# A change to a kernel

A Trainium2 kernel in raw Bass. Each change is traced through the code before it is run; then its result is given, and at the end why.

## The inputs

From the reference program:

~~~python
D_MODEL = 1024
BATCH = 1
SEQ = 256
DEPTH = 1
N_BRANCH = 4
BRANCH_W = D_MODEL // 2
DN_HEADS = 4
DN_DK = BRANCH_W // DN_HEADS
DN_DV = BRANCH_W // DN_HEADS
DN_CHUNK = 64
CONV_W = 4
GM_GROUPS = 4
GM_CH = BRANCH_W // GM_GROUPS
GM_CHUNK = 128
SW_HEADS = 8
SW_KV_HEADS = 2
SW_HD = BRANCH_W // SW_HEADS
SW_WINDOW = 128
SW_BLOCK = 128
MEM_LEN = 256
XM_HEADS = 4
XM_HD = BRANCH_W // XM_HEADS
EPS = 1e-6
NEG_INF = -1e30
IN_SPLITS = [
    3 * BRANCH_W,
    BRANCH_W,
    DN_HEADS,
    DN_HEADS,
    2 * BRANCH_W,
    BRANCH_W,
    SW_HEADS * SW_HD,
    SW_KV_HEADS * SW_HD,
    SW_KV_HEADS * SW_HD,
    BRANCH_W,
    XM_HEADS * XM_HD,
    BRANCH_W,
    N_BRANCH * D_MODEL,
]
D_IN = sum(IN_SPLITS)
DEPTH_2 = 2
N_MIXERS = 2
RMS_EPS = 1e-6
FFN_HIDDEN = 2816
Q_BLOCK = 128
NEG = -1e30
MLA_HEADS = 16
MLA_Q_LORA = 384
MLA_KV_LORA = 256
MLA_NOPE = 64
MLA_ROPE = 32
MLA_V = 64
ROPE_THETA = 10000.0
NSA_HEADS = 16
NSA_GROUPS = 4
NSA_QK = 64
NSA_V = 64
def setup_inputs(seed=0):
    out = dict(first_inputs(seed))
    for name, value in second_inputs(seed + 1).items():
        if name != "x":
            out[name + "_2"] = value
    return out
def setup_inputs(seed=0):
    import zlib
    import numpy as np
    out = dict(_drawn_inputs(seed))
    spreads = {}
    factors = {'norm_mem': 5.956,
     'sinks': 6.086,
     'ffn_norm_a_2': 8.0,
     'mix_norm_2': 8.0,
     'ffn_norm_b_2': 8.0,
     'final_norm_2': 32.648,
     'mla_q_norm_2': 8.0,
     'mla_kv_norm_2': 8.0,
     'nsa_cmp_pos_k_2': 22.44,
     'nsa_cmp_pos_v_2': 30.912,
     'rel_bias_2': 4.884}
    for name, (base, spread) in spreads.items():
        noise = np.random.default_rng([zlib.crc32(name.encode()), seed]).standard_normal(out[name].shape)
        drawn = base * np.exp(spread * noise) if base else spread * noise
        out[name] = __import__('jax').numpy.asarray(drawn.astype(out[name].dtype))
    for name, factor in factors.items():
        out[name] = (out[name] * factor).astype(out[name].dtype)
    return out
~~~

## The kernel

This version passes the check below. Parts that the changes do not touch are left out, as marked.

~~~python
import numpy as np
from contextlib import ExitStack
import concourse.bass as bass
from concourse import mybir
F32 = mybir.dt.float32
F32R = mybir.dt.float32r
ALU = mybir.AluOpType
ACT = mybir.ActivationFunctionType
AX = mybir.AxisListType
P = 128
S = 256
TT = S // P
D = 1024
KC = D // P
TW = 2048
CW = TW // KC
# ... lines 17 to 24 left out
SW_H, SW_KV, SW_D, SW_WIN = 8, 2, 64, 128
XM_H = 4
MLA_H, MLA_QL, MLA_KVL, MLA_N, MLA_R, MLA_V = 16, 384, 256, 64, 32, 64
# ... lines 28 to 32 left out
PAIRS = TT * DN_H
# ... lines 34 to 36 left out
def plan():
    t = ["mk0", "mk1", "mv0", "mv1"]
    t += ["xmq0", "xmq1", "xmz0", "xmz1"]
    t += ["swq0", "swq1", "swkv", "swz0", "swz1"]
    t += ["gmv0", "gmv1", "gmu0", "gmu1", "gmz0", "gmz1"]
# ... lines 42 to 63 left out
GATE_AND_UP = {f"f{f}{part}{i}" for f in range(4) for part in "gu" for i in range(FT)}
USED = {"ba": KC * P, "ng": KC * P, "uq0": 1536, "uq1": 1536, "uq2": 1536}
# ... lines 66 to 90 left out
def constants():
# ... lines 92 to 94 left out
    def put(name, a):
        con[:, CON[name]:CON[name] + a.shape[1]] = a
    put("ident", (i == j) * 1.0)
    put("upto", (j <= i) * 1.0)
    put("ones", np.ones((P, P)))
    dist = P + j - np.arange(2 * P)[None, :]
    put("causal", np.where(dist >= 0, 0.0, NEG))
    put("window", np.where((dist >= 0) & (dist < SW_WIN), 0.0, NEG))
    put("rowok", (j + P * np.arange(TT)[None, :] >= CMP_L - 1) * 1.0)
    half = MLA_R // 2
    inv = np.float32(10000.0) ** (-np.arange(half, dtype=np.float32) * np.float32(2.0) / MLA_R)
    ang = np.arange(S, dtype=np.float32)[None, :] * inv[:, None].astype(np.float32)
    put("cos", np.tile(np.cos(ang), (8, 1)))
    put("sin", np.tile(np.concatenate([np.sin(ang), -np.sin(ang)]), (4, 1)))
# ... lines 109 to 121 left out
    return con, level.reshape(P, LEVELS * P), hot
def lay_out(a):
    def cols(w, c0, n=CW):
        k = w.shape[0] // P
        return w[:, c0:c0 + n].reshape(k, P, n).transpose(1, 0, 2).reshape(P, k * n)
    def narrow(w, c0, n):
        return cols(np.concatenate([w[:, c0:c0 + n], np.zeros((D, P - n), np.float32)], axis=1), 0, P)
# ... lines 129 to 142 left out
    def put(name, t):
        stream[TILE[name], :, :t.shape[1]] = t
    for j in range(2):
        rows = slice(512 * j, 512 * j + 512)
        put(f"mk{j}", cols(mkv, CW * j))
        put(f"mv{j}", cols(mkv[rows], BW, 512))
        for name, o in (("xmq", o_xq), ("swq", o_sq), ("gmu", o_uv), ("gmz", o_gz)):
            put(f"{name}{j}", cols(w_in, o + CW * j))
        for name, o in (("xmz", o_xz), ("swz", o_sz), ("gmv", o_uv + BW), ("dnz", o_z)):
            put(f"{name}{j}", cols(w_in[rows], o, 512))
    put("swkv", cols(w_in, o_sk))
    put("ba", narrow(w_in, o_b, 2 * DN_H))
    for j in range(6):
        put(f"dn{j}", cols(w_in, o_qkv + CW * j))
    for n in range(NBR):
        for h in range(2):
            for g in range(2):
                put(f"gate{n}{h}{g}", cols(w_in[512 * g:512 * g + 512], o_g + D * n + 512 * h, 512))
            put(f"up{n}{h}", cols(a["w_up"][0, n], 512 * h, 512))
    for j in range(4):
        for name, w in (("out", a["w_out"]), ("mlao", a["mla_w_o_2"]), ("nsao", a["nsa_w_o_2"])):
            put(f"{name}{j}", cols(w[0][512 * (j % 2):512 * (j % 2) + 512], 512 * (j // 2), 512))
        put(f"nq{j}", cols(win_n, CW * j))
    for f in range(4):
        ab, l = "ab"[f % 2], f // 2
        g, u, d = (a[f"ffn_{ab}_w_{x}_2"][l] for x in ("gate", "up", "down"))
        for i in range(FT):
            put(f"f{f}g{i}", cols(g, CW * i))
            put(f"f{f}u{i}", cols(u, CW * i))
            put(f"f{f}d{i}", cols(d[CW * i:CW * (i + 1)], 0, D))
    put("mlain0", cols(win_m, 0))
    put("mlain1", cols(win_m, CW))
    rope = win_m[:, 640:672]
    last = np.concatenate([win_m[:, 512:640], np.zeros((D, 64), np.float32), rope, rope[:, 16:],
                           rope[:, :16]], axis=1)
# ... lines 178 to 184 stand in the diff
    put("uk", cols(np.ascontiguousarray(kv[:, :, 0]).reshape(MLA_KVL, D), 0, D))
    put("uv", cols(np.ascontiguousarray(kv[:, :, 1]).reshape(MLA_KVL, D), 0, D))
    for n, name in enumerate(("nkc", "nvc", "nks", "nvs", "nkw", "nvw")):
        put(name, cols(win_n, D + CW * n))
    put("ng", narrow(win_n, 2560, 3 * NSA_H))
    vec = np.zeros((P, NVEC), np.float32)
    for name, v in (("pre", a["norm_pre"][0]), ("mem", a["norm_mem"][0]), ("fa0", a["ffn_norm_a_2"][0]),
                    ("fa1", a["ffn_norm_a_2"][1]), ("mx0", a["mix_norm_2"][0]), ("mx1", a["mix_norm_2"][1]),
                    ("fb0", a["ffn_norm_b_2"][0]), ("fb1", a["ffn_norm_b_2"][1]),
                    ("qn", a["mla_q_norm_2"][0]), ("kvn", a["mla_kv_norm_2"][0]),
                    ("conv", a["conv_w"][0])):
        v = v.reshape(-1, P).T
        vec[:, VEC[name]:VEC[name] + v.shape[1]] = v
    row = np.zeros((P, NROW), np.float32)
    for name, v in (("onorm", a["dn_norm"][0]), ("gmn", a["gm_norm"][0]), ("bs", a["spatial_b"][0].reshape(-1)),
                    ("dtb", np.tile(a["dt_bias"][0], TT)), ("alog", np.tile(a["a_log"][0], TT)),
                    ("sink", a["sinks"][0])):
# ... lines 202 to 204 left out
    tok = lambda v: v[0].reshape(TT, P, D).transpose(1, 0, 2)
    blk = lambda w: w[0].reshape(CMP_L // 2, P, P).transpose(1, 0, 2).reshape(P, TW)
    pos = lambda p: p[0].reshape(CMP_L // 2, P).T
    tbl = np.full((BUCKETS + 1, NSA_H), NEG, np.float32)
    tbl[:BUCKETS] = a["rel_bias_2"]
    arrays = {
        "stream": stream, "x": tok(a["x"]), "mem": tok(a["mem"]), "row": row, "con": con,
# ... lines 212 to 220 left out
def build(nc, A, out):
    ctx = ExitStack()
    with ctx:
# ... lines 224 to 261 left out
        up_ps = ctx.enter_context(nc.psum_tensor("ps6", [P, 1024], F32))
# ... lines 263 to 292 left out
        dn = carve(scr, [("cin", 3120), ("cact", 3072), ("tok", 3072), ("kb", 1024), ("rw", 512),
# ... lines 294 to 297 left out
        mlc = carve(late, [("rot", 512), ("kr", 512)], 1280)
        ml_turned = [r3(ml["y"][:, 1024 * n:1024 * n + 1024], 4) for n in range(2)]
# ... lines 300 to 339 left out
        def split_low_half(dve, t, half):
# ... lines 341 to 343 left out
            ins = nc.vector.tensor_tensor(low_of(t, c), raw[t % SLOTS][:, c], high_of(t, c).bitcast(F32),
# ... lines 345 to 351 left out
        class Chain:
            def __init__(self, eng, name):
                self.eng, self.sem, self.n = eng, s_(name), 0
            def mark(self, ins):
                ins.then_inc(self.sem, 1)
                self.n += 1
            def link(self, ins):
                self.mark(ins)
# ... lines 360 to 428 left out
        def updated(name, part=PARTS - 1):
            return PARTS * UPDATES.index(name) + part + 1
# ... lines 431 to 459 left out
        def pool_norm(pool, ch, name, tiles=range(TT)):
# ... lines 461 to 472 left out
        def pool_first_part(pool, ch, name, t, count):
            pool.wait_ge(squared, count)
            part = part_mean[name][:, 2 * t:2 * t + 1]
            ch.mark(nc.gpsimd.tensor_scalar(part, part, 1.0, EPS, ALU.mult, ALU.add))
# ... lines 477 to 515 left out
        def pe_late_turn(pe, name, t, chunks, part):
            pe.wait_ge(x_ready, updated(NORM_OF[name], part))
# ... lines 518 to 604 left out
        def pe_plain(pe, name, kind, after=None, acts=NT_):
# ... lines 606 to 620 left out
        HALVES = ["mv0", "gmv0", "out2", "mlao0", "mlao2", "nsao0", "nsao2"]
# ... lines 622 to 688 left out
        xm_v = [with_ones(xm["v"], t, XM_H, P) for t in range(TT)]
        sw_v_ = [with_ones(sw["v"], t, SW_KV, SW_D) for t in range(TT)]
        ml_v_ = [with_ones(v, 0, MLA_H, MLA_V) for v in (mls["v0"], ml["v1"])]
# ... lines 692 to 696 left out
        sw_qs, ns_qs = stacked(sw_queries, SW_H), stacked(ns_queries, NSA_H)
# ... lines 698 to 700 left out
        for h in range(XM_H):
            UNITS.append(dict(products=[(xm["q"][:, S * h:S * h + S], xm["k"][:, S * h:S * h + S])],
                              v=[v[:, h, :] for v in xm_v], d=P, causal=False, mask=None, scale=P ** -0.5))
        for h in range(SW_H):
            kv = h // (SW_H // SW_KV)
            UNITS.append(dict(products=[(sw_qs[:, h, :], k[:, kv, :]) for k in sw_ks],
                              v=[v[:, kv, :] for v in sw_v_], d=64, causal=True, mask=window, scale=SW_D ** -0.5))
        for h in range(MLA_H):
            UNITS.append(dict(products=[(r3(ml["q"], MLA_H)[:, h, :], r3(ml["k"], MLA_H)[:, h, :])],
# ... lines 710 to 717 left out
        XM0, SW0 = 0, XM_H
        MLA0 = SW0 + SW_H
        NSA0 = MLA0 + MLA_H
# ... lines 721 to 727 left out
        neg_sink = tiny(SW_H)
        def out_at(a):
            if a < SW0:
# ... lines 731 to 794 left out
        def pe_units(pe, first, n, lead, ready, fill=None, y=None):
# ... lines 796 to 814 left out
            def values(a):
                u = UNITS[a]
                pe.wait_ge(at_copied[a % 2], a // 2 + 1)
                if a >= SW0:
# ... lines 819 to 831 left out
            for a in range(first, first + n + 3):
                if a in (first + 2, first + 3):
                    lead(a - first - 2)
# ... lines 835 to 845 left out
                    values(a - 3)
                c, odd = divmod(a - (first + n - 2 * KC) - 7, 2)
                if y and odd == 0 and 0 <= c < KC - 2:
                    heads_here(pe, y, c)
                    pe_y(pe, y, c)
        def copy_probs(eng, a):
            w = cols_of(UNITS[a], 0).stop
            eng.wait_ge(at_turned, a + 1)
            if a >= 2:
                eng.wait_ge(at_out, a - 1)
            if a % 2 == 0:
                ins = nc.scalar.activation(at_p[0][:, 0:w], ps[2][:, 0:w], ACT.Copy)
# ... lines 858 to 864 stand in the diff
                if first <= a - 2 < first + n:
                    copy_probs(act, a - 2)
                if a < first + n:
                    u, b, r = UNITS[a], a % 3, a % RING
                    act.wait_ge(at_max, a + 1)
                    if a >= 3:
                        act.wait_ge(at_turned, a - 2)
                    if sinks:
                        if a >= first + RING:
                            act.wait_ge(at_read, 2 * ((a - RING) // 2) + 2)
                        at = TT * (a % 2)
                        nc.scalar.activation(at_sinkexp[a // 2 % 3][:, at:at + TT], at_nm[r], ACT.Exp,
                                             bias=row[:, ROW["sink"] + a - first:ROW["sink"] + a - first + 1])
                    src = at_s[b] if u["causal"] else ps[a % 2]
                    for t in (1, 0):
                        c = cols_of(u, t)
                        last = nc.scalar.activation(at_s[b][:, c], src[:, c], ACT.Exp,
# ... lines 882 to 887 stand in the diff
            for name in splits:
                act_step(act, name)
            if y:
                act_y(act, y, 3)
        def dve_scores(dve, ch, a, sinks):
            u, b, r = UNITS[a], a % 3, a % RING
            dve.wait_ge(at_scored, a + 1)
            if a >= 3:
                dve.wait_ge(at_turned, a - 2)
            if not u["causal"]:
                for t in (1, 0):
                    ch.mark(nc.vector.tensor_reduce(at_mx[r][:, t:t + 1], ps[a % 2][:, cols_of(u, t)], AX.X, ALU.max))
                return
            for t in (1, 0):
                c = cols_of(u, t)
                m = u["mask"] if t == 1 else u["mask"][:, P:2 * P]
                scale = q_negscale[:, t:t + 1] if u["scale"] is None else -u["scale"]
                most = neg_sink[:, a - SW0:a - SW0 + 1] if sinks else 3e38
                last = nc.vector.tensor_tensor_reduce(at_s[b][:, c], ps[a % 2][:, c], m, scale, most, ALU.add, ALU.min,
                                                      at_nm[r][:, t:t + 1])
            last.then_inc(at_max, 1)
        def dve_single_units(dve, ch, first, n, evac, lead, last_loads):
# ... lines 910 to 916 stand in the diff
                    dve.wait_ge(at_out, e + 1)
                    o, inv = out_at(e)[0], at_inv[e % 3]
                    ch.mark(nc.vector.reciprocal(inv[:, 0:TT], o[:, P:2 * (P + 1):P + 1]))
                if a < first + n:
                    dve_scores(dve, ch, a, False)
                ch.join()
                if a < first + n:
                    nc.vector.tensor_scalar(at_nm[a % RING], at_mx[a % RING], -UNITS[a]["scale"], None, ALU.mult)\
                        .then_inc(at_max, 1)
                if e >= first:
                    evac(e, o, inv).then_inc(at_read, 1)
        def dve_units(dve, ch, first, n, evac, lead, sinks=False, y=None, weigh=None, splits=()):
            for a in range(first, first + n + 5):
                if a in (first + 2, first + 3):
                    lead(a - first - 2)
                p, odd = divmod(a - 4, 2)
                ready = odd and first <= a - 4 < first + n
                if ready:
# ... lines 935 to 937 left out
                    if sinks:
                        ch.mark(nc.vector.tensor_tensor(by_unit(at_sums[p % 3]), sums, by_unit(at_sinkexp[p % 3]), ALU.add))
                    else:
                        ch.mark(nc.vector.reciprocal(by_unit(inv), sums))
                if a < first + n:
                    dve_scores(dve, ch, a, sinks)
                if ready and sinks:
                    ch.join()
                    ch.mark(nc.vector.reciprocal(inv, at_sums[p % 3]))
                elif ready and weigh:
                    ch.join()
                    ch.mark(weigh(p, inv))
# ... lines 950 to 955 left out
            for name in splits:
# ... lines 957 to 959 left out
        def bc(ap, n):
            return ap.unsqueeze(2).broadcast_to([ap.shape[0], ap.shape[1], n])
        def rep(ap, n):
            return ap.unsqueeze(1).broadcast_to([ap.shape[0], n, ap.shape[1]])
# ... lines 964 to 976 left out
        def act_step(act, name):
            if TILE[name] + 2 < NT:
                split_high(act, TILE[name] + 2)
# ... lines 980 to 989 left out
        d_beta, d_z, d_az, d_l, d_sp, d_ea, d_g, d_egc, d_dm, d_ekd = (tiny(PAIRS) for _ in range(10))
# ... lines 991 to 997 left out
        tok = dn["tok"].rearrange("p (t c d) -> p t c d", t=TT, c=12)
# ... lines 999 to 1010 left out
        (dn_conv, dn_act, dn_turn, dn_tok, dn_sum, dn_ready, dn_fm, dn_fa, dn_fd, dn_absz,
         dn_exps, dn_g, dn_gcs, dn_gcd, dn_egs, dn_diff, dn_ed, dn_kk, dn_la, dn_lm, dn_p, dn_pc, dn_y,
         dn_t, dn_u, dn_uc, dn_wc, dn_o0, dn_sc, dn_vnd, dn_osum, dn_out,
         dn_level, dn_tap0, dn_bas) = (
            s_("dn_" + n) for n in ("conv", "act", "turn", "tok", "sum", "ready", "fm", "fa", "fd",
# ... lines 1016 to 1021 left out
        kn_ = lambda t: [tok[:, t, 4 + h, :] for h in range(DN_H)]
        qn_ = lambda t: [tok[:, t, h, :] for h in range(DN_H)]
# ... lines 1024 to 1030 left out
        def xm_evac(a, o, inv):
            for t in range(TT):
                c = slice(P * (a - XM0), P * (a - XM0) + P)
# ... lines 1034 to 1064 left out
        def dve_low_keys(keys, n, src, part=slice(None)):
            for (own, to, k), (_, _, high_) in list(zip(key_parts(keys[1], n), key_parts(keys[0], n)))[part]:
# ... lines 1067 to 1366 left out
        first = [late[:, 2048:3072], dn["tok"][:, 0:1024]]
# ... lines 1368 to 1423 left out
        (ml_chigh, ml_sum, ml_ms, ml_rs, ml_diag, ml_spread, ml_rows, ml_kvm, ml_kvhigh, ml_kvlow, ml_kr,
         ml_krd, ml_qrd, ml_q, ml_qa, ml_qd, ml_ka, ml_kd, ml_va, ml_vd, ml_v) = (
            s_("ml_" + n) for n in ("chigh", "sum", "ms", "rs", "diag", "spread", "rows", "kvm", "kvhigh",
                                    "kvlow", "kr", "krd", "qrd", "q", "qa", "qd", "ka", "kd", "va", "vd", "v"))
# ... lines 1428 to 1440 left out
        MLA_SCALE = (MLA_N + MLA_R) ** -0.5
        mq, mk_ = r3(ml["q"], MLA_H), r3(ml["k"], MLA_H)
        mrot = r3(mlc["rot"], 2)
# ... lines 1444 to 1476 left out
        def _(sp):
            sp.dma_start(norm_src["mem"][:, 0, :], A["mem"][:, 0, :]).then_inc(mem_here[0], 16)
            sp.dma_start(norm_src["mem"][:, 1, :], A["mem"][:, 1, :]).then_inc(mem_here[1], 16)
            for b in range(4):
                c = slice(512 * b, 512 * b + 512)
                sp.dma_start(raw[0][:, c], A["stream"][0, :, c]).then_inc(raw_here[0] if b == 3 else first_here[b], 16)
            for b, here in enumerate((second_here, raw_here[1])):
                c = slice(1024 * b, 1024 * b + 1024)
                sp.dma_start(raw[1][:, c], A["stream"][1, :, c]).then_inc(here, 16)
            for t in range(2, SLOTS):
                sp.dma_start(raw[t][:], A["stream"][t]).then_inc(raw_here[t], 16)
            for t in range(SLOTS, 2 * SLOTS):
                sp.wait_ge(w_low, t - SLOTS + 1)
                sp.dma_start(raw[t % SLOTS][:], A["stream"][t]).then_inc(raw_here[t % SLOTS], 16)
                if t == SLOTS:
                    sp.dma_start(x[:, :, :], A["x"]).then_inc(x_here, 16)
                    sp.dma_start(con[:, CON["upto"]:NCON], A["con"][:, CON["upto"]:NCON]).then_inc(row_here, 16)
                    sp.dma_start(row[:], A["row"]).then_inc(row_here, 16)
            def sp_tiles(sp, first, end):
                with sp.Fori(first, end) as i:
                    for c in range(SLOTS):
                        tile = sp.snap(i * SLOTS + c)
                        sp.wait_ge(w_low, i * SLOTS + (c - SLOTS + 1))
                        sp.dma_start(raw[c][:], A["stream"][bass.ds(tile, 1)].rearrange("o p w -> (o p) w"))\
                            .then_inc(raw_here[c], 16)
# ... lines 1502 to 1521 stand in the diff
            for t in range(TT):
                sp.wait_ge(norm_scaled, TT * len(SCALED) + t + 1)
                sp.dma_start(out[:, t, 512:1024], finished(2 * t + 1)).then_inc(out_written, 16)
            sp.wait_ge(out_written, 16 * PARTS)
        @block.gpsimd
        def _(pool):
            ch = Chain(pool, "pool_chain")
            nc.gpsimd.memset(sw["k"], 0.0).then_inc(zeroed, 1)
            ch.mark(nc.gpsimd.memset(power, -0.5))
            ch.link(nc.gpsimd.memset(one_col, 1.0))
            for v in xm_v + sw_v_:
                last = nc.gpsimd.memset(v[:, :, v.shape[2] - 1:v.shape[2]], 1.0)
# ... lines 1534 to 1561 left out
            pool.wait_ge(ns_linec, 1)
            pool.dma_start(line, nt_["line"][0:NSA_H, :]).then_inc(ns_lined, 16)
            for v in ml_v_:
                last = nc.gpsimd.memset(v[:, :, MLA_V:MLA_V + 1], 1.0)
            last.then_inc(zeroed, 1)
            pool_both_norms(pool, ch, "mx0")
            root_here(pool, "mx0")
            for t in range(TT):
                nc.gpsimd.tensor_scalar(m_diag[:, t, :], ident, norm_rs["mx0"][:, t:t + 1], 1.0, ALU.mult, ALU.mult)\
                    .then_inc(ml_diag, 1)
            pool.wait_ge(ml_ms, 2)
            nc.gpsimd.tensor_tensor(m_rs, m_ms, power[:, 0:4], ALU.pow).then_inc(ml_rs, 1)
            pool.wait_ge(ml_rs, 1)
# ... lines 1575 to 1580 stand in the diff
            pool.dma_start(nl["w1"], A["w1"].rearrange("p m w -> p (m w)")).then_inc(ns_w1, 16)
            pool.dma_start(w2s[:, :, :], A["w2"]).then_inc(ns_w1, 16)
            pool.dma_start(poss[:, :, :], A["pos"]).then_inc(ns_w1, 16)
            nc.gpsimd.memset(n_kc, 0.0)
            for m in range(2):
                nc.gpsimd.memset(xx5[m][:, NSA_G, :], 0.0).then_inc(zeroed, 1)
            zeroed_here(pool, "xv")
            pool.wait_ge(ns_w1, 48)
            for m in range(2):
                nc.gpsimd.tensor_copy(xx5[m][:, NSA_G, 0:CMP_L:2], poss[:, m, :]).then_inc(ns_posed, 1)
            nc.gpsimd.memset(nl["vc"], 0.0).then_inc(zeroed, 1)
            pool_late_root(pool, ch, "f2")
            pool.wait_ge(ns_lined, 16)
# ... lines 1594 to 1614 left out
        def _(act):
# ... lines 1616 to 1648 left out
            for t in range(TT):
# ... lines 1650 to 1654 left out
                bank_read(f"mv{t}", nc.scalar.activation(xm_v[t][:, :, 0:P], r3(pair_bank("mv0", t)[:, :], XM_H), ACT.Copy,
                                                         scale=norm_rs["mem"][:, t:t + 1]))
            for j in range(2):
                name = f"xmq{j}"
                act_step(act, name)
                bank_read(name, nc.scalar.activation(xm["q"][:, 512 * j:512 * j + 512], read_bank(act, name)[:, :],
                                                     ACT.Copy))
            def act_z(name, z):
                act_step(act, f"{name}1")
                act.wait_ge(w_used, TILE[f"{name}1"] + 1)
                for t in range(TT):
                    bank_read(f"{name}{t}", nc.scalar.activation(as3(z, TT)[:, t, :], pair_bank(f"{name}0", t)[:, :],
                                                                 ACT.Silu))
            def act_swq(j):
                name = f"swq{j}"
# ... lines 1670 to 1681 stand in the diff
            act.wait_ge(w_used, TILE["swkv"] + 1)
            bank_read("swkv", nc.scalar.activation(sw_vt, ps[3][:, S:2 * S], ACT.Copy))
            act_step(act, "swz0")
            act_turn(act, "ym")
            act_high_keys(sw_ks, SW_KV, r3(ps[3][:, 0:S], 1)).then_inc(stack_high, 1)
            act.wait_ge(sw_turned, 1)
            for t in range(TT):
# ... lines 1689 to 1695 stand in the diff
                    half_here(act, "gmv0")
                else:
                    act.wait_ge(w_used, TILE["gmv1"] + 1)
                bank_read(f"gmv{t}", nc.scalar.activation(as3(gm["v"], TT)[:, t, :], pair_bank("gmv0", t)[:, :],
                                                          ACT.Gelu_apprx_tanh))
            act_turn(act, "yc")
            wait_bank(act, "gmv0")
            wait_bank(act, "gmv1")
            for t in range(TT):
                nc.scalar.activation(gm["sq"][:, 512 * t:512 * t + 512], gm["v"][:, 512 * t:512 * t + 512],
                                     ACT.Square, accum_out=gm_ss[:, t:t + 1]).then_inc(gm_sum, 1)
            for name, dst, func in (("gmu0", gm["u"][:, 0:512], ACT.Gelu_apprx_tanh),
# ... lines 1708 to 1717 left out
            for j in range(6):
                name = f"dn{j}"
                act_step(act, name)
                if j == 3:
                    act.wait_ge(dn_absz, 1)
                    nc.scalar.activation(r3(d_beta, TT), r3(d_ba, TT)[:, :, 0:DN_H], ACT.Sigmoid).then_inc(dn_exps, 1)
# ... lines 1724 to 1740 left out
            for c in range(2 * DN_H):
                last = nc.scalar.activation(dn["cin"][:, 1024 + P * c:1024 + P * c + P], tok[:, 1, c, :], ACT.Square,
# ... lines 1743 to 1805 left out
                .then_inc(ns_linec, 1)
            act_norm(act, "f0", (1,))
            act_ffn(act, 0, "mx0")
            for j in range(3):
                name = f"mlain{j}"
                act_step(act, name)
                bank = read_bank(act, name)
                for c in (2 * j, 2 * j + 1):
                    src = bank[:, S * (c % 2):S * (c % 2) + S]
                    if c < 3:
                        nc.scalar.activation(ch_[:, c, :], src, ACT.Copy, scale=vcol("qn", c))
                    elif c < 5:
                        nc.scalar.activation(m_kv[:, c - 3, :], src, ACT.Copy, scale=vcol("kvn", c - 3))
# ... lines 1819 to 1827 stand in the diff
                    nc.scalar.activation(ch_[:, 3:5, :], m_kvn, ACT.Copy).then_inc(ml_kvhigh, 1)
                act_step(act, f"uq{j}")
                for b in range(2):
                    uq_here(act, j, b)
                    h = 8 * (j - 1) + 4 * b
                    nc.scalar.activation(mq[0:64, h:h + 4:2, :], r3(ps[2 * (j % 2) + b][0:64, :], 2), ACT.Copy)\
                        .then_inc(ml_qa, 1)
                if j == 1:
                    act.wait_ge(ml_spread, 2)
                    nc.scalar.activation(m_rows[:, S:2 * S], ps[7][:, S:2 * S], ACT.Copy).then_inc(ml_rows, 1)
            act_step(act, "uk")
            for b in range(4):
                uk_here(act, b)
                nc.scalar.activation(mk_[0:64, 4 * b:4 * b + 4:2, :], r3(ps[4 + b][0:64, :], 2), ACT.Copy)\
# ... lines 1842 to 1844 left out
            def act_v(part):
                if part:
# ... lines 1847 to 1849 left out
            act_units(act, MLA0, MLA_H, act_v, y="mly", splits=("uv", "mlao0"))
# ... lines 1851 to 1894 left out
            def act_vw(part):
                if part:
                    act_token_values("nvw", ns_v["vw"])
            act_units(act, NSA0, 2 * NSA_H, act_vw, y="nsy", splits=("nvw", "nsao0"))
# ... lines 1899 to 1917 left out
        def _(dve):
# ... lines 1919 to 1945 left out
            ch.link(nc.vector.tensor_tensor(r3(xm["k"], 4), r3(xm["k"], 4), rep(root_row[:, :], 4), ALU.mult))
            dve.wait_ge(row_here, 32)
            ch.mark(nc.vector.tensor_scalar(neg_sink, rowof("sink", SW_H), -1.0, None, ALU.mult))
            for name in ("xmq0", "xmq1", "xmz0", "xmz1"):
                dve_step(dve, name)
            def dve_lead(part, name, z):
                if part == 0:
# ... lines 1953 to 1960 left out
            dve_single_units(dve, ch, XM0, XM_H, xm_evac, lambda part: dve_lead(part, "swq0", ("xmz0", "xmz1")),
# ... lines 1962 to 1971 left out
            def sw_evac(p, o, inv):
                yo, zo = (pair_of_heads(as3(b, TT), 2 * p - SW0, SW_D) for b in (sw["y"], sw["z"]))
                ch.link(nc.vector.tensor_tensor(yo, o, spread(inv, SW_D), ALU.mult))
                return nc.vector.tensor_tensor(yo, yo, zo, ALU.mult)
            dve_units(dve, ch, SW0, SW_H, sw_evac, lambda part: dve_lead(part, "gmv0", ("swz0", "swz1")), sinks=True)
# ... lines 1977 to 1997 left out
            for b in range(2):
                for t in range(TT):
                    src = ps[1 + b].rearrange("p (g t c) -> p g t c", g=2, t=TT)[:, :, t, :]
                    dst = gm["sq"].rearrange("p (g t c) -> p g t c", g=4, t=TT)[:, 2 * b:2 * b + 2, t, :]
                    ch.mark(nc.vector.tensor_tensor(dst, src, bs[:, 2 * b:2 * b + 2, :], ALU.add))
# ... lines 2003 to 2009 left out
            for j in range(6):
# ... lines 2011 to 2026 left out
                for tap in range(1, 4):
                    for c in (2 * j, 2 * j + 1):
                        w = vcol("conv", 12 * tap + c)
                        ins = nc.vector.scalar_tensor_tensor(out=cact[:, c, :], in0=cin[:, c, tap:tap + S],
# ... lines 2031 to 2034 left out
                        else:
                            ch.mark(ins)
                    if tap < 3:
                        ch.join()
            for j in range(6):
                dve.wait_ge(dn_turn, j + 1)
                nc.vector.tensor_copy(tok[:, :, 2 * j:2 * j + 2, :],
                                      ps[j % 4].rearrange("p (t c d) -> p t c d", t=TT, c=2)).then_inc(dn_tok, 1)
            nc.vector.tensor_copy(r3(d_Lm, PAIRS), bc(d_g, P)).then_inc(dn_g, 1)
            dve.wait_ge(dn_tok, 6)
            sqb = dn["cin"][:, 0:2048].rearrange("p (t c d) -> p t c d", t=TT, c=2 * DN_H)
            ch.link(nc.vector.tensor_tensor(sqb[:, 0], tok[:, 0, 0:8, :], tok[:, 0, 0:8, :], ALU.mult))
            nc.vector.tensor_reduce(d_ss[:, 0:8], sqb[:, 0], AX.X, ALU.add).then_inc(dn_sum, 1)
            dve_step(dve, FIRST[0][0])
            dve.wait_ge(dn_gcs, 1)
            ch.link(nc.vector.tensor_copy(d_gc, ps[0][:, 0:16]))
            nc.vector.tensor_tensor(d_dm, d_gc[:, 8:16], d_gc[:, 0:8], ALU.subtract).then_inc(dn_gcd, 1)
            for n in range(PAIRS):
                nc.vector.scalar_tensor_tensor(out=pair(d_E, n), in0=pair(ps[1 + n // 4], n % 4),
                                               scalar=d_gc[:, n:n + 1], in1=upto, op0=ALU.subtract, op1=ALU.mult)\
                    .then_inc(dn_diff, 1)
            dve_step(dve, FIRST[0][1])
            mixer_root_here(dve, "dn_in")
            rs = r3(d_rs, TT)
            ch.link(nc.vector.tensor_scalar(rs[:, :, 0:DN_H], rs[:, :, 0:DN_H], float(P) ** -0.5, None, ALU.mult))
# ... lines 2060 to 2068 stand in the diff
                ch.mark(nc.vector.tensor_tensor(kb[:, t], tok[:, t, 4:8, :], bc(d_beta[:, 4 * t:4 * t + 4], P),
                                                ALU.mult))
            ch.join()
            dve.wait_ge(dn_egs, 2)
            nc.vector.tensor_tensor(r3(dn["rw"], 4), kb[:, 1], bc(d_egc[:, 4:8], P), ALU.mult)
            nc.vector.tensor_tensor(r3(dn["kd"], 4), tok[:, 0, 4:8, :], bc(d_ekd[:, 0:4], P), ALU.mult)
            nc.vector.tensor_tensor(r3(d_qg, 4), tok[:, 1, 0:4, :], bc(d_egc[:, 4:8], P), ALU.mult)\
                .then_inc(dn_ready, 1)
            dve_first_up(dve, 0)
            for n, (_, dst, b) in enumerate(DN_TURNS):
                if n % 2:
                    dve.wait_ge(dn_fm, n + 1)
                    nc.vector.tensor_copy(dst, ps[b][:, :]).then_inc(dn_fd, 1)
            dve_step(dve, FIRST_UP[0])
            dve.wait_ge(dn_ed, 1)
            for b in range(2):
                dve.wait_ge(dn_kk, 2 + b)
                c = slice(512 * b, 512 * b + 512)
                ch.mark(nc.vector.tensor_tensor(d_L[:, c], ps[1 + b][:, :], d_E[:, c], ALU.mult))
            ch.join()
            dve.wait_ge(dn_level, 16)
            def mask_level(l):
                for b in range(2):
# ... lines 2092 to 2094 left out
                    nc.vector.tensor_tensor(r3(d_Lms[l % 2][:, c], 4), r3(d_L[:, c], 4),
                                            rep(d_level[:, l, :], 4), ALU.mult).then_inc(dn_lm, 1)
# ... lines 2097 to 2100 left out
                c = slice(512 * b, 512 * b + 512)
                nc.vector.tensor_tensor(d_A[:, c], ps[(3, FREE)[b]][:, :], d_E[:, c], ALU.mult).then_inc(dn_la, 1)
            dve.wait_ge(dn_lm, 2)
            ch.mark(nc.vector.tensor_tensor(r3(d_TT, PAIRS), rep(ident, PAIRS), r3(d_Lms[0], PAIRS), ALU.subtract))
            dve_step(dve, FIRST[1][0])
            dve.wait_ge(dn_la, 2)
            mask_level(1)
            ch.join()
            for b in range(2):
                dve.wait_ge(dn_p, b + 1)
                nc.vector.tensor_tensor(r3(d_T[:, 512 * b:512 * b + 512], 4), rep(ident, 4), r3(ps[b][:, :], 4),
                                        ALU.subtract).then_inc(dn_t, 1)
# ... lines 2113 to 2118 stand in the diff
                    if l < LEVELS - 1:
                        nc.vector.tensor_tensor(d_T[:, c], d_T[:, c], ps[2 + b][:, :], ALU.subtract)
                    nc.vector.tensor_tensor(d_TT[:, c], d_TT[:, c], ps[6 + b][:, :], ALU.subtract)\
                        .then_inc(dn_t, 1)
                if l == 2:
                    dve.wait_ge(dn_la, 2)
                    nc.vector.tensor_tensor(r3(d_A, PAIRS), r3(d_A, PAIRS), rep(upto, PAIRS), ALU.mult).then_inc(dn_la, 1)
                if l == 3:
                    dve_step(dve, FIRST[1][1])
                dve.wait_ge(dn_t, 2 * l + 2)
            dve_step(dve, "dnz0")
            dve.wait_ge(dn_u, 1)
# ... lines 2131 to 2137 left out
            ch.mark(nc.vector.tensor_copy(o[:, 0:512], ps[3][:, :]))
            dve.wait_ge(dn_o0, 4)
            ch.mark(nc.vector.tensor_copy(o[:, 512:1024], ps[0][:, :]))
# ... lines 2141 to 2146 left out
            ch.link(nc.vector.tensor_tensor(r3(o, PAIRS), r3(o, PAIRS), bc(d_or, P), ALU.mult))
            ch.link(nc.vector.tensor_tensor(r3(o, PAIRS), r3(o, PAIRS), rep(rowof("onorm", P), PAIRS), ALU.mult))
# ... lines 2149 to 2196 left out
            k_bank, kr = ps[bank_of("mlain2")][64:128, S:2 * S], mlc["kr"]
            ch.mark(nc.vector.tensor_tensor(mrot[64:128, 0, :], k_bank, cos_[64:128], ALU.mult))
# ... lines 2199 to 2201 left out
            ch.mark(nc.vector.tensor_tensor(kr[64:96, 0:S], mrot[64:96, 0, :], mrot[96:128, 1, :], ALU.subtract))
            ch.mark(nc.vector.tensor_tensor(kr[96:128, 0:S], mrot[96:128, 0, :], mrot[64:96, 1, :], ALU.add))
            dve_step(dve, "uq0")
# ... lines 2205 to 2207 left out
            for n, width in enumerate((MLA_QL, MLA_KVL)):
# ... lines 2209 to 2212 left out
            dve.wait_ge(ml_rows, 1)
            nc.vector.tensor_tensor(kr[64:128, S:2 * S], kr[64:128, 0:S], m_rows[64:128, 0:S],
                                    ALU.mult).then_inc(ml_kr, 1)
            for b in range(2):
                uq_here(dve, 0, b)
                for n, table in enumerate((cos_, sin_)):
                    last = nc.vector.tensor_tensor(ml_turned[n][:, 2 * b:2 * b + 2, :], r3(ps[b], 2), rep(table, 2),
                                                   ALU.mult)
                last.then_inc(ml_qd, 1)
            for j in (1, 2):
                if j == 2:
                    dve.wait_ge(ml_rows, 2)
                    nc.vector.tensor_tensor(m_kvn, m_kv, rep(m_rows[:, S:2 * S], 2), ALU.mult).then_inc(ml_kvm, 1)
# ... lines 2226 to 2231 left out
                for b in range(2):
                    uq_here(dve, j, b)
                    h = 8 * (j - 1) + 4 * b
                    nc.vector.tensor_copy(mq[0:64, h + 1:h + 4:2, :], r3(ps[2 * (j % 2) + b][64:128, :], 2))\
                        .then_inc(ml_qd, 1)
            for b in range(4):
                uk_here(dve, b)
                nc.vector.tensor_copy(mk_[0:64, 4 * b + 1:4 * b + 4:2, :], r3(ps[4 + b][64:128, :], 2))\
# ... lines 2240 to 2242 left out
            def dve_v(part):
                if part == 0:
# ... lines 2245 to 2248 left out
            dve_units(dve, ch, MLA0, MLA_H, ml_evac, dve_v, y="mly", splits=("uv",))
# ... lines 2250 to 2272 left out
            for m, name in enumerate(("nkc", "nvc")):
# ... lines 2274 to 2279 left out
                for g in range(2):
                    c = slice(64 * g, 64 * g + 64)
                    nc.vector.tensor_tensor(dst[0:64, g], src[c], root_two[c], ALU.mult)
                    ins = nc.vector.tensor_tensor(dst[64:128, g, :, 0:S - 1], src[c, :, 1:S], root_two[c, :, 1:S],
# ... lines 2284 to 2301 left out
            def low_keys(n, keys, part=slice(None)):
                dve.wait_ge(stack_high, STACKED + 4 + 2 + n + 1)
                ins = dve_low_keys(keys, NSA_G, r3(ns["new"], 2), part)
                if part.stop is None:
# ... lines 2306 to 2328 left out
            for t in range(TT):
# ... lines 2330 to 2336 left out
                nc.vector.tensor_tensor(st, st, bc(n_mx[:, c], k), ALU.subtract).then_inc(ns_cm, 1)
# ... lines 2338 to 2353 left out
            for t in range(TT):
                for half in range(2):
# ... lines 2356 to 2358 left out
                    nc.vector.tensor_tensor(
                        ny[:, t, 512 * half:512 * half + 512].rearrange("p (h d) -> p h d", h=8),
                        r3(ps[(2, 3, 6, 7)[n]], 8), bc(n_cg[:, NSA_H * t + h0:NSA_H * t + h0 + 8], 64), ALU.mult)\
# ... lines 2362 to 2374 left out
            dve_units(dve, ch, NSA0, 2 * NSA_H, nsa_evac, lambda part: low_keys(1, ns_ks["kw"], (slice(0, 2), slice(2, None))[part]), y="nsy", weigh=nsa_weigh, splits=("nvw",))
# ... lines 2376 to 2390 left out
        def _(pe):
# ... lines 2392 to 2447 left out
            def first_of_gmv(t):
                last = pe_pair(pe, "gmv0", 0, t)
                if t:
                    last.then_inc(w_used, 1)
            def rest_of_gmv(t):
                if t == 0:
                    pe_pair(pe, "gmv0", 1, 0).then_inc(half_done, 1)
                else:
                    pe_pair(pe, "gmv0", 1, 1, NT_, range(2))
            pe_units(pe, XM0, XM_H, lambda j: pe_half(pe, "swq0", "F", j), {},
                     lambda j: pe_half(pe, "swq1", "F", j))
            pe_swkv(pe)
            pe.wait_ge(at_read, XM0 + XM_H)
# ... lines 2461 to 2467 left out
            for name in ("swq0", "swq1"):
# ... lines 2469 to 2472 left out
            pe_units(pe, SW0, SW_H, first_of_gmv, {}, rest_of_gmv)
            pe_pair(pe, "gmv0", 1, 1, NT_, range(2, 4)).then_inc(w_used, 1)
            pe.wait_ge(at_read, SW0 + SW_H)
# ... lines 2476 to 2579 left out
            for n in range(PAIRS):
                last = nc.tensor.matmul(pair(ps[n // 4], n % 4), pair(d_TT, n), tok[:, n // 4, 8 + n % 4, :],
# ... lines 2582 to 2656 left out
            for j in range(3):
                t = TILE[f"uq{j}"]
                weights_here(pe, t)
                for b in range(2):
                    if j == 2:
                        pe.wait_ge(ml_qd, b + 1)
                    for c in range(2):
                        last = by_feature(ps[2 * (j % 2) + b][:, S * c:S * c + S], slot(t, 3, 512), P * (2 * b + c),
                                          C_, 3)
                    last.then_inc(w_used if b else ml_q, 1)
                    if j == 0 and b == 0:
                        pe.wait_ge(ml_chigh, 3)
                        for n, chunks in enumerate((range(3), range(3, 5))):
                            for tt in range(TT):
                                at = TT * n + tt
                                for c in chunks:
                                    last = nc.tensor.matmul(ps[6][:, at:at + 1], m_sq[:, c, P * tt:P * tt + P],
                                                            ones[:, 0:1], start=c == chunks[0], stop=c == chunks[-1])
                        last.then_inc(ml_sum, 1)
                    if j == b and j < 2:
                        pe.wait_ge(ml_diag, TT * j + TT)
                        for n in range(TT * j, TT * j + TT):
                            last = nc.tensor.matmul(pair(ps[7], n), ones, m_diag[:, n, :], start=True, stop=True)
                        last.then_inc(ml_spread, 1)
            wait_bank(pe, "mlain2")
            pe.wait_ge(ml_ms, 2)
            pe.wait_ge(ml_rows, 2)
            pe.wait_ge(ml_kvlow, 1)
            t = TILE["uk"]
            weights_here(pe, t)
            for c in range(8):
                last = by_feature(ps[4 + c // 2][:, S * (c % 2):S * (c % 2) + S], slot(t, 2, D), P * c, C_, 2, 3)
                if c % 2:
                    last.then_inc(w_used if c == 7 else ml_q, 1)
            t = TILE["uv"]
            weights_here(pe, t)
            pe.wait_ge(ml_qa, 4)
            pe.wait_ge(ml_qd, 6)
            def v_part(n, bank):
                return by_token(bank[:, :], slot(TILE["uv"], 2, D), 512 * (n % 2), 512, C_, 2, n // 2, 3)
            v_part(0, ps[2]).then_inc(ml_v, 1)
# ... lines 2698 to 2704 stand in the diff
                if part == 0:
                    v_part(2, ps[4]).then_inc(ml_v, 1)
                    pe.wait_ge(ml_va, 1)
                    pe.wait_ge(ml_vd, 1)
                else:
                    v_part(3, ps[5]).then_inc(w_used, 1)
            pe_units(pe, MLA0, MLA_H, rest_of_v, {MLA0: lambda: pe.wait_ge(ml_va, 2),
                                                 MLA0 + MLA_H // 2: lambda: pe.wait_ge(ml_vd, 2)}, y="mly")
            pe_y_out(pe, "mly")
            pe_y_out_rest(pe, "mly", "f1")
            pe_ffn(pe, 1, "f2")
            pe_ffn(pe, 2, "mx1")
            pe_first_feature(pe, "nkc", "mx1")
# ... lines 2718 to 2790 left out
            def window_values(part):
                pe_half(pe, "nvw", "T", part)
                if part:
# ... lines 2794 to 2801 left out
def kernel(**inputs):
# ... lines 2803 to 2811 left out
    return np.ascontiguousarray(np.asarray(y).transpose(1, 0, 2)).reshape(1, S, D)
~~~

## The check

Each version is built for the chip and then run in the instruction-level simulator with its race detector on. The run must end, and the outputs must be finite and agree with the reference within bounds. A version can fail by a data race, a semaphore race, a deadlock, NaN or inf, wrong values, a read of memory that it has not written, or a refusal by the build. The simulator fills memory that was never written with NaN and refuses most reads of bytes that still belong to an earlier tile. The race detector takes semaphore waits and drains, with what follows from them, as order. Queue order serves between TensorE's matmuls and transposes, except in the row-tile case below; on another engine it does not order a compute instruction's write after an earlier compute instruction's read, whatever the distance. It also counts as data races, when nothing orders them, two engines on one PSUM bank and 32-partition quadrant, reads included; two matmuls from different row tiles of one tiling mode into one bank and quadrant; and two Pool instructions in which different Q7 cores both read or both write the same 16 partitions, the cores being counted from each operand's start partition. A wait on an engine's compute instruction covers its earlier compute instructions. Most reads of SBUF or PSUM bytes last written under another tensor's name are refused, padding included.

## Change 1, to the kernel above

~~~diff
--- before.py
+++ after.py
@@ -178,7 +178,7 @@
     put("mlain2", cols(last, 0))
     q = wuq.reshape(MLA_QL, MLA_H, MLA_N + MLA_R)
     nope, rope = (np.ascontiguousarray(v).reshape(MLA_QL, -1) for v in (q[:, :, :MLA_N], q[:, :, MLA_N:]))
-    put("uq0", cols(rope, 0, 512))
+    put("uq0", cols(rope.reshape(MLA_QL, 4, 4, MLA_R).transpose(0, 2, 1, 3).reshape(MLA_QL, 512), 0, 512))
     for j in range(2):
         put(f"uq{j + 1}", cols(nope, 512 * j, 512))
     kv = wukv.reshape(MLA_KVL, MLA_H, 2, 64)
@@ -858,7 +858,7 @@
             else:
                 ins = nc.scalar.activation(at_p[1][:, 0:w], ps[3][:, 0:w], ACT.Copy)
             ins.then_inc(at_copied[a % 2], 1)
-        def act_units(act, first, n, lead, sinks=False, y=None, splits=()):
+        def act_units(act, first, n, lead, sinks=False, y=None, splits=(), behind={}):
             for a in range(first, first + n + 3):
                 if a in (first + 2, first + 3):
                     lead(a - first - 2)
@@ -882,6 +882,8 @@
                                                     scale=-1.0 if u["causal"] else u["scale"],
                                                     bias=at_nm[r][:, t:t + 1])
                     last.then_inc(at_exp, 1)
+                if a - first in behind:
+                    behind[a - first]()
                 b, off = divmod(a - (first + n - 2 * KC) - 10, 4)
                 if y and off == 0 and b >= 0:
                     act_y(act, y, b)
@@ -910,7 +912,7 @@
             for a in range(first, first + n + 4):
                 if a in (first + 2, first + 3):
                     lead(a - first - 2)
-                if a == first + n:
+                if a == first + n + 1:
                     last_loads()
                 e = a - 4
                 if e >= first:
@@ -1502,20 +1504,18 @@
             def sp_tile(sp, t):
                 sp.wait_ge(w_low, t - SLOTS + 1)
                 sp.dma_start(raw[t % SLOTS][:], A["stream"][t]).then_inc(raw_here[t % SLOTS], 16)
-            def sp_latent_rows(sp):
-                sp.wait_ge(ml_kr, 1)
-                sp.dma_start(mk_[64:128, :, :], rep(mlc["kr"][64:128, S:2 * S], MLA_H)).then_inc(ml_krd, 16)
+            def sp_turned_queries(sp):
                 sp.wait_ge(ml_qd, 2)
                 for j in range(4):
                     for n in range(2):
-                        sp.dma_start(mq[64 + 32 * n:96 + 32 * n, j::4, :], ml_turned[n][32 * j:32 * j + 32])\
+                        sp.dma_start(mq[64 + 32 * n:96 + 32 * n, 4 * j:4 * j + 4, :], ml_turned[n][32 * j:32 * j + 32])\
                             .then_inc(ml_qrd, 16)
             latent = TILE["uv"] // SLOTS
             sp_tiles(sp, 2, latent)
             for t in range(SLOTS * latent, SLOTS * latent + SLOTS):
                 sp_tile(sp, t)
                 if t == TILE["uv"]:
-                    sp_latent_rows(sp)
+                    sp_turned_queries(sp)
             sp_tiles(sp, latent + 1, NT // SLOTS)
             for t in range(NT // SLOTS * SLOTS, NT):
                 sp_tile(sp, t)
@@ -1575,6 +1575,10 @@
             for t in range(TT):
                 nc.gpsimd.tensor_scalar(m_diag[:, TT + t, :], ident, m_rs[:, TT + t:TT + t + 1], 1.0, ALU.mult, ALU.mult)\
                     .then_inc(ml_diag, 1)
+            pool.wait_ge(ml_diag, 4)
+            pool.wait_ge(ml_kr, 1)
+            nc.gpsimd.tensor_copy(mk_[64:128, :, :], rep(mlc["kr"][64:128, S:2 * S], MLA_H)).then_inc(ml_krd, 1)
+            pool.wait_ge(ml_krd, 1)
             pool_late_root(pool, ch, "f1")
             pool.wait_ge(x_ready, updated("mla"))
             pool.wait_ge(ns_lined, 16)
@@ -1670,12 +1674,8 @@
                 act_high_queries(sw_qs, j, read_bank(act, name)[:, :]).then_inc(stack_high, 1)
             act_step(act, "xmz0")
             act_z("xmz", xm["z"])
-            def act_first_swq(part):
-                if part == 0:
-                    act_step(act, "swq0")
-                else:
-                    act_swq(0)
-            act_units(act, XM0, XM_H, act_first_swq)
+            act_units(act, XM0, XM_H, lambda part: None if part else act_step(act, "swq0"),
+                      behind={XM_H - 1: lambda: act_swq(0)})
             act_step(act, "swq1")
             act_swq(1)
             act_step(act, "swkv")
@@ -1689,7 +1689,8 @@
                 last = nc.scalar.activation(sw_v_[t][:, :, 0:SW_D], r3(ps[2][:, P * t:P * t + P], SW_KV), ACT.Copy)
             last.then_inc(stack_high, 1)
             act_z("swz", sw["z"])
-            act_units(act, SW0, SW_H, lambda part: None if part else act_step(act, "gmv0"), sinks=True)
+            act_step(act, "gmv0")
+            act_units(act, SW0, SW_H, lambda part: None, sinks=True)
             act_step(act, "gmv1")
             for t in range(TT):
                 if t == 0:
@@ -1819,9 +1820,9 @@
                     if c < 5:
                         last = nc.scalar.activation(m_sq[:, c, :], src, ACT.Square)
                 last.then_inc(ml_chigh, 1)
+            act_step(act, "uq0")
             act.wait_ge(ml_spread, 1)
             nc.scalar.activation(m_rows[64:128, 0:S], ps[7][64:128, 0:S], ACT.Copy).then_inc(ml_rows, 1)
-            act_step(act, "uq0")
             for j in (1, 2):
                 if j == 2:
                     act.wait_ge(ml_kvm, 1)
@@ -2060,9 +2061,6 @@
             for t in range(TT):
                 ch.mark(nc.vector.tensor_tensor(tok[:, t, 0:8, :], tok[:, t, 0:8, :], bc(d_rs[:, 8 * t:8 * t + 8], P),
                                                 ALU.mult))
-            for t in range(TT):
-                ch.mark(nc.vector.tensor_tensor(tok[:, t, 8:12, :], tok[:, t, 8:12, :],
-                                                bc(d_beta[:, 4 * t:4 * t + 4], P), ALU.mult))
             ch.join()
             kb = heads(dn["kb"])
             for t in range(TT):
@@ -2113,6 +2111,10 @@
             for l in range(1, LEVELS):
                 if l + 1 < LEVELS:
                     mask_level(l + 1)
+                if l == 2:
+                    for t in range(TT):
+                        ch.mark(nc.vector.tensor_tensor(tok[:, t, 8:12, :], tok[:, t, 8:12, :],
+                                                        bc(d_beta[:, 4 * t:4 * t + 4], P), ALU.mult))
                 for b in range(2):
                     c = slice(512 * b, 512 * b + 512)
                     dve.wait_ge(dn_y, 2 * (l - 1) + b + 1)
@@ -2698,7 +2700,7 @@
             v_part(1, ps[3]).then_inc(ml_v, 1)
             pe.wait_ge(ml_ka, 4)
             pe.wait_ge(ml_kd, 4)
-            pe.wait_ge(ml_krd, 16)
+            pe.wait_ge(ml_krd, 1)
             pe.wait_ge(ml_qrd, 16 * 8)
             zeroed_here(pe, "mla_ones")
             def rest_of_v(part):
~~~

### Trace

1. Hunks in order.
   - `lay_out`: the columns of stream tile `uq0` are permuted.
   - `act_units`: a `behind` hook runs after a unit's exps.
   - `dve_single_units`: `last_loads()` moves from `a == first + n` to `first + n + 1`.
   - SP: the DMA filling `mk_[64:128]` is dropped. The query DMAs now write heads `4j:4j+4`.
   - Pool: waits on `ml_diag` 4 and `ml_kr` 1, a `tensor_copy` into `mk_[64:128]` that increments `ml_krd` by 1, and a wait on it.
   - ACT, XM: `act_swq(0)` moves from the lead to `behind[3]`.
   - ACT, SW: `act_step(act, "gmv0")` is hoisted ahead of the units.
   - ACT, MLA: `act_step(act, "uq0")` goes ahead of the `ml_spread` wait.
   - DVE: scaling of `tok[:, t, 8:12, :]` by `d_beta` moves into the level loop at `l == 2`.
   - PE: `ml_krd` wait goes from 16 to 1.

2. Permutation. `rope.reshape(MLA_QL, 4, 4, MLA_R)` indexes head `h = 4a + b`. After `transpose(0, 2, 1, 3)`, column block `4b + a` holds head `4a + b`. A 128-column chunk `c` therefore holds heads c, 4+c, 8+c and 12+c at partitions 0, 32, 64 and 96. PE writes chunk `2 * b + c` into `ps[..][:, S*c:...]`, and DVE puts it in `ml_turned[n][:, 2*b:2*b+2, :]`. Partition block `32*j`, chunk c is then head `4j + c`.
   - The DMA sends `ml_turned[n][32j:32j+32]`, shape [32, 4, 256], to `mq[.., 4*j:4*j+4, :]`: heads 4j..4j+3 with c = 0..3. First trip, j=0: heads 0-3. Last, j=3: heads 12-15.
   - Within a head the 32 rows keep their order, and `cos`/`sin` repeat every 32 partitions (8 × 16 and 4 × 32), so the tables still match. The values agree.

3. SP waits. `ml_kr` is no longer waited on by SP. Do the query DMAs need it? They read `ml_turned`, written by DVE instructions whose last one per bank increments `ml_qd`. `sp.wait_ge(ml_qd, 2)` covers both banks. Eight DMAs still give 128, which matches `16 * 8` at PE. Closed.

4. Pool copy, legality. Operands are `mlc["kr"][64:128, S:2*S]` broadcast to [64, 16, 256] and `mk_[64:128, :, :]`. Both are SBUF, start at partition 64, have one input and touch no PSUM. `kr[64:128, S:2*S]` is written by DVE with `.then_inc(ml_kr, 1)`, and Pool waits for 1. No unwritten bytes are read.

5. Pool copy, core overlap. Counted from start partition 64, core 0 serves partitions 64-79, whereas core 4 serves them in the full-height `m_diag` instructions. The Trainium skill (GPSIMD engine reference) says consecutive Pool instructions are no barrier between cores. Before it stands `pool.wait_ge(ml_diag, 4)`. Two increments come from the first `m_diag` loop and two from the second, so 4 means all are finished, earlier Pool work included. After it stands `pool.wait_ge(ml_krd, 1)`. Both sides are ordered.

6. Can Pool's new wait form a cycle? `ml_kr` needs DVE past `dve.wait_ge(ml_rows, 1)`. ACT gives that after `ml_spread` 1, which PE gives after `ml_diag` 2 and the `ml_sum` matmuls. Pool has already issued all four `ml_diag` increments. `ml_ms`, which Pool awaited earlier, follows `ml_sum`. Nothing in this chain needs Pool's later `pool_late_root(pool, ch, "f1")`, and PE reaches `f1` only after the MLA units. No cycle.

7. Is `mk_` now written too early? Formerly the DMA came after SP's `uv` load. Now it follows `ml_kr` alone. That implies PE is past the f0 feed-forward, `mlain` and `ml_sum`, with ACT and DVE also past their f0 work by program order and the `ml_rows` chain. The carve of `ml["k"]` is left out, so aliasing cannot be listed. Of the printed names still live there (`C_`, `m_kv`, `m_rows`, `ml["y"]`, `ml["q"]`), `C_`, `ml["y"]` and `ml["q"]` are used beside `mk_` later, since ACT's and DVE's `mk_[0:64]` writes precede the units while `mq` and the latent are live. No printed line shows a conflict.
   - PE reads `mk_` after `pe.wait_ge(ml_krd, 1)`. That is the only printed waiter with the old value, and it is updated.

8. ACT, `behind`. With XM0=0 and XM_H=4 the key is 3. At a=3 ACT does `copy_probs(1)`, exp(3), then `act_swq(0)`. That last needs PE's second `swq0` half, issued by PE's lead at a=3 (`lead(a - first - 2)`). PE at a=3 depends on `at_copied` for unit 0 and on unit 2 or earlier, all produced by ACT at a ≤ 2 or by a=3 work issued before the hook. ACT does not block PE.
   - Does DVE wait on `stack_high` for `swq0` before it gives `at_max` 4, which exp(3) needs? DVE's lead(1) at a=3 is given `"swq0"` and `("xmz0", "xmz1")`; of its body only `if part == 0:` is printed, so at part 1 it likely waits for nothing. `last_loads` now runs at a=5, after `at_max` 4. The order of `stack_high` increments (swq0, swq1, keys, values) is unchanged, so counts hold.

9. `last_loads` at a=5. DVE now passes `evac(0)` at a=4 first, needing `at_out` 1. PE runs `values(0)` at a=3 (`values(a - 3)`), needing `at_copied[0]` 1 from ACT at a=2. If PE's `swq1` fill, in left-out lines, awaits these loads at a ≥ 4, `at_out` 1 is already on its way. At a=5 the loads still precede the wait `at_out` 2. The loop runs to first+n+3 = 7, so the call happens exactly once. Closed on the printed lines.

10. `act_step("gmv0")` ahead of SW. It splits tile `gmv0 + 2` = `gmu0` high. Which slot must be free is in left-out lines. `act_z("swz")` just before waits `w_used` for `swz1`, the tile right before `gmv0`. A three-slot ring then needs nothing more. Raw data for `gmu0` depends on SP and on DVE's low splits, and DVE needs no exp of SW to get through the `swz` steps. No printed cycle appears.

11. `act_step("uq0")` ahead of `ml_spread`. It splits two tiles ahead. PE frees `mlain2` and then `uq0` without waiting on `ml_rows` (the wait for 2 comes after all three `uq`). DVE's own `dve_step(dve, "uq0")` already stands before its `ml_rows` wait. Closed.

12. The beta scaling. `tok[:, t, 8:12, :]` is first read by PE in `matmul(pair(ps[n // 4], n % 4), pair(d_TT, n), tok[:, n // 4, 8 + n % 4, :]`, with `d_TT` complete only at the last level. A wait on that last `dn_t` covers earlier DVE instructions, the l=2 scaling included, provided the last level is at least 2. The code has `if l == 3`, so it is. The norm products touch `0:8` and `kb` uses `4:8`, so no printed instruction between wanted scaled values. `d_beta` was already read by DVE for `kb`. The source `tok` was covered by `dve.wait_ge(dn_tok, 6)`. The two `ch.mark`s raise the chain count consistently for the next join. PE reads only q and k parts meanwhile, so no write after read arises.

13. Weighing. The arithmetic permutation is exact, Pool's copy is fenced on both sides, and the moved ACT and DVE steps show no cycle. The riskiest new access is the Pool `tensor_copy` at partition 64, closed by `pool.wait_ge(ml_diag, 4)` before it and `pool.wait_ge(ml_krd, 1)` after it. What remains open is unseen slot counts and query-wait lines, where a deadlock would be the likeliest fault. The forecast is a pass.

Verdict before the run: it passes the check (chance of passing: 82 in 100).

### Result

The version failed with a data race.

~~~text
PsumBankConflict: PSUM bank conflict (core 0): PE WRITE(ps6) and the earlier Activation READ(ps6) both use PSUM bank 7, partitions 64-95, and nothing orders them: the earlier instruction is Activation instruction #361 and engine PE is only synchronized with Activation instructions through #360.
Prior Instruction I-1057 : ACT Activation wait:S[ml_spread]>=1 out=[dt.float32@scr_set+918784:[[14336, 64], [1, 256]]] in=[dt.float32@ps6_set+66048:[[1024, 64], [1, 256]], 0, 1, 0] func=ActivationFunctionType.Copy  update:S[ml_rows]++1
Current Instruction I-6892 :  PE Matmult wait:S[ml_diag]>=4 out=[dt.float32@ps6_set+768:[[1024, 128], [1, 128]]] in=[dt.float32@late_set+5632:[[7168, 128], [1, 128]], dt.float32@con_set+384:[[1568, 128], [1, 128]]] start_tensor_calc=True stop_tensor_calc=True tile_size=(128, 128) tile_position=(0, 0) 
~~~

## Trying a fix

ACT's `m_rows[64:128, 0:S]` copy, instruction #361, reads bank 7 through `ps[7]`; PE's `pair(ps[7], n)` product after `ml_diag` 4 writes the same bank, at other columns. No PE wait names that read. Step 11 checked progress but missed the order carried by `act_step(act, "uq0")`: it stood behind the copy, and DVE's `dve_step(dve, "uq0")` likely awaited its split before giving `ml_ms`, on which Pool's last `ml_diag` increments rest. With the step moved ahead, the chain reaches PE only through #360, likely that split. PE must await `ml_rows` 1, the copy's own increment, before its second spread. A wait there keeps the moved step; the later `ml_rows` 2 wait already protects the other half before `uk`.

~~~diff
--- before.py
+++ after.py
@@ -2678,4 +2678,6 @@
                     if j == b and j < 2:
                         pe.wait_ge(ml_diag, TT * j + TT)
+                        if j:
+                            pe.wait_ge(ml_rows, 1)
                         for n in range(TT * j, TT * j + TT):
                             last = nc.tensor.matmul(pair(ps[7], n), ones, m_diag[:, n, :], start=True, stop=True)
~~~

`ml_rows` 1 is ACT's increment on the reading copy itself, so every product of the second spread follows it. The copy needs `ml_spread` 1, which PE gives at j=0, and the split of `uq2`, which likely needs only tiles PE has finished; no cycle shows. The second `ml_rows` increment follows `ml_spread` 2, hence this wait. A later conflict, such as early writing of `mk_` over an unseen alias, may still be hidden. Chance of passing: 83 in 100.

The patched version passed the check.

The pass confirms that the wait closes the conflict without a deadlock, in the simulator (the patched version was not run on a chip). It cures the fault and keeps `act_step(act, "uq0")` ahead; what it takes away, the overlap of the read with the second spread, was the conflict itself. The route through DVE's split guesses at left-out lines. "PE must await" is too strong: Pool awaiting `ml_rows` 1 before its last `ml_diag` increments would order it too.

## Why change 1 failed

The Trainium skill's PSUM page decides: two engines on one bank and quadrant must be ordered, whatever the columns. Before the change the read stood ahead of the `uq0` step, so a wait reaching PE from that step likely covered it. The page measured TensorE writes against ScalarE reads raising `PSUM_COLLISION`, mostly with wrong read data; both are to be expected on a chip when they overlap (not run).

The trace in hindsight. Step 11 went wrong. It noted that PE proceeds "without waiting on `ml_rows` (the wait for 2 comes after all three `uq`)" and wrote "Closed", having tested the move for deadlock only. That remark is true, but it bears on order too: with no earlier wait on `ml_rows`, PE could be ordered after the read of `ps[7]` only by a less direct route, and the step did not ask whether the move kept one.

The printed loop shows the write to check: `if j == b and j < 2` gives a second round at j = b = 1 into `pair(ps[7], 2)` and `pair(ps[7], 3)`, with `ml_diag` as its only wait inside that branch. Pool's new wait on `ml_kr` stands after the `ml_diag` increments and adds no order to them. Step 13 then named the Pool copy as the riskiest access and left this read unweighed.

To carry over. When a PSUM access is moved past another instruction on its engine, look for the accesses by other engines, reads included, to that bank and quadrant before and after it, and find waits, direct or through other engines, that order them with the access in its new place; a check for deadlock alone does not close the move.
